# A change to a kernel

A Trainium2 kernel in raw Bass. Each change is traced through the code before it is run; then its result is given, and at the end why.

## The inputs

From the reference program:

~~~python
D_MODEL = 1024
BATCH = 1
SEQ = 256
DEPTH = 2
CHUNK = 64
EPS = 1e-6
HEAD_DIM = 64
ATTN_WIDTH = D_MODEL // 2
ATTN_HEADS = ATTN_WIDTH // HEAD_DIM
ROPE_DIM = HEAD_DIM // 4
ROPE_THETA = 500000.0
IDX_HEADS = 4
IDX_DIM = 64
IDX_SCALE = (IDX_DIM ** -0.5) * (IDX_HEADS ** -0.5)
TOPK_MAX = 256
QBLOCK = 64
CONV_WIDTH = D_MODEL // 2
CONV_GROUPS = 8
CONV_K = 3
N_BRANCH = 2
MLP_HIDDEN = 4 * D_MODEL
PROJ_SIZES = (ATTN_WIDTH, ATTN_WIDTH, ATTN_WIDTH, IDX_HEADS * IDX_DIM, IDX_DIM, IDX_HEADS,
              CONV_WIDTH, CONV_WIDTH, CONV_WIDTH, N_BRANCH * D_MODEL)
IN_COLS = sum(PROJ_SIZES)
DEPTH_2 = 1
N_HEADS_A = 8
N_KV_A = 2
GROUP_A = N_HEADS_A // N_KV_A
N_HEADS_B = 8
WINDOW = 128
WIN_BLOCK = 128
T5_BUCKETS = 32
T5_MAX_DIST = 128
GRID_W = 64
NA_ROWS = 8
NA_COLS = 16
PEER_HEADS = 8
PEER_KEYS = 128
N_EXPERTS = PEER_KEYS * PEER_KEYS
PEER_QDIM = 256
PEER_HALF = PEER_QDIM // 2
PEER_TOPK = 16
PEER_CHUNK = 128
NEG = -1e30
W_QA = N_HEADS_A * HEAD_DIM
def setup_inputs(seed=0):
    out = dict(first_inputs(seed))
    for name, value in second_inputs(seed + 1).items():
        if name != "x":
            out[name + "_2"] = value
    return out
def setup_inputs(seed=0):
    import zlib
    import numpy as np
    out = dict(_drawn_inputs(seed))
    spreads = {}
    factors = {'norm1_g_2': 4.387,
     'sink_a_2': 64.0,
     'out_norm_a_2': 58.667,
     'out_norm_b_2': 51.328,
     'final_g_2': 23.235,
     'norm2_g_2': 13.419}
    for name, (base, spread) in spreads.items():
        noise = np.random.default_rng([zlib.crc32(name.encode()), seed]).standard_normal(out[name].shape)
        drawn = base * np.exp(spread * noise) if base else spread * noise
        out[name] = __import__('jax').numpy.asarray(drawn.astype(out[name].dtype))
    for name, factor in factors.items():
        out[name] = (out[name] * factor).astype(out[name].dtype)
    return out
~~~

## The kernel

This version passes the check below. Parts that the changes do not touch are left out, as marked.

~~~python
import math
import numpy as np
from contextlib import ExitStack
import concourse.bass as bass
from concourse import mybir
F32 = mybir.dt.float32
F32R = mybir.dt.float32r
U32 = mybir.dt.uint32
ALU = mybir.AluOpType
ACT = mybir.ActivationFunctionType
AX = mybir.AxisListType
ENG = mybir.EngineType
P = 128
T, D = 256, 1024
NT, KD = T // P, D // P
LAYERS = 2
H, DH = 8, 64
W = H * DH
KW = W // P
IH = 4
# ... lines 21 to 23 left out
HID = 4 * D
KH = HID // P
# ... lines 26 to 30 left out
PH, PK, PT = 8, 128, 16
BIAS_W = T + P
T5_W = BIAS_W + P
NA_DR = 2 * ROWS - 1
ROOT_GUESS = float(0x5F3759DF)
BIG = 1e30
OUT_OF_BLOCK = -3.0e38
TAKEN = -3.4e38
# ... lines 39 to 45 stand in the diff
N_MIXER2 = 18 + KD
N_QUERY = 2 * PH
# ... lines 48 to 54 stand in the diff
    def wait(self, *marks):
        for mark in marks:
            if mark is None:
                continue
            sem, value = mark
            if isinstance(value, int):
                if self.seen.get(sem.name, 0) >= value:
                    continue
                self.seen[sem.name] = value
            self.eng.wait_ge(sem, value)
    def done(self, instruction):
        instruction.then_inc(self.sem, 1)
        self.n += 1
        return self.sem, self.n
    def go(self, marks, method, *args, **kw):
        self.wait(*marks)
# ... lines 71 to 77 stand in the diff
        def sb(c, name, shape, dt=F32):
            return c.enter_context(nc.sbuf_tensor(name, shape, dt))
        def sem(name):
            return ctx.enter_context(nc.semaphore(name))
# ... lines 82 to 88 left out
        w_lo = sb(ctx, "w_lo", [P, RING, PIECE], F32R)
        u_hi = sb(ctx, "u_hi", [P, KD, T], F32R)
# ... lines 91 to 98 stand in the diff
        one, one_r = sb(ctx, "one", [P, 1]), sb(ctx, "one_r", [P, 1], F32R)
        c_col = c_col[:, :]
        bank = [ctx.enter_context(nc.psum_tensor(f"bank{i}", [P, 512], F32)) for i in range(8)]
        landed = [sem(f"landed{i}") for i in range(RING)]
        s_hi = sem("s_hi")
        s_split = sem("s_split")
# ... lines 105 to 112 stand in the diff
        s_biased = sem("s_ada_biased")
        s_ada = sem("s_ada")
# ... lines 115 to 134 left out
        PE = Line(nc.tensor, sem("s_pe"))
        AC = Line(nc.scalar, sem("s_ac"))
        VE = Line(nc.vector, sem("s_ve"))
        lines = (PE, AC, VE)
        compute = bass.OrderedEngineSet([ENG.PE, ENG.Activation, ENG.DVE])
        V, S, M, G = nc.vector, nc.scalar, nc.tensor, nc.gpsimd
# ... lines 141 to 144 left out
        def split_hi(c):
# ... lines 146 to 149 left out
            nc.scalar.activation(w_hi[:, s, :], raw[:, s, :], ACT.Copy).then_inc(s_hi, 1)
        def split_lo(c):
            s = c % RING
            nc.vector.wait_ge(s_hi, dyn(RING) + (c + 1))
            nc.vector.tensor_tensor(w_lo[:, s, :], raw[:, s, :], w_hi[:, s, :].bitcast(F32),
                                    ALU.subtract).then_inc(s_split, 1)
# ... lines 156 to 172 left out
        def piece_b(o, rhs_hi, rhs_lo, kt=KD, parts=1, last=False, ready=None):
            s = next_piece(last)
            for part in range(parts):
                for k in range(kt):
                    if ready is not None:
                        PE.wait(*ready[k])
                    col = (part * kt + k) * P
                    i = mm3(o[part], w_hi[:, s, col:col + P], w_lo[:, s, col:col + P],
                            rhs_hi[:, k, :], rhs_lo[:, k, :], k == 0, k == kt - 1)
            return used(i)
# ... lines 183 to 193 left out
        def piece_a(o, lhs, ks, width, first, final, banks=()):
# ... lines 195 to 214 left out
        norm_late, junk_mark, got_sums = [], [None], [None]
        free = {}
        def take(i):
            PE.wait(*free.get(i, ()))
        def keep_clock(b, n):
            for _ in range(n):
                M.matmul(bank[b][:, :], one_r[:, 0:1].to_broadcast([P, P]), one_r[:, 0:1].to_broadcast([P, 512]),
                         start=True, stop=True, skip_group_check=True)
        def transposes(b, sources, marks):
            take(b)
            PE.wait(*marks)
            for j, src in enumerate(sources):
                i = M.transpose(bank[b][:, j * P:(j + 1) * P], src, ident)
            return PE.done(i)
        def split_bank(src, hi, lo, mark, extra=()):
            m = AC.go((mark, *extra), S.activation, hi, src, ACT.Copy)
            return VE.go((m, mark), V.tensor_tensor, lo, src, hi.bitcast(F32), ALU.subtract), m
        def root(ss, n, m, width=1):
# ... lines 233 to 236 left out
            VE.wait(m1)
            marks = [m] * n
# ... lines 239 to 258 left out
        def add_chunk(x, tt, n, scale=None):
            b = 2 * tt + n
            cols = x[:, tt, n * 512:(n + 1) * 512]
            if scale is None:
                m = VE.go((bank_marks[tt][n],), V.tensor_tensor, cols, cols, bank[b][:, :], ALU.add)
            else:
                m = VE.go((bank_marks[tt][n], scale[1]), V.scalar_tensor_tensor, cols, bank[b][:, :],
# ... lines 266 to 289 stand in the diff
            at["piece"] += count - 1
            for tt in range(NT):
                for n in range(2):
# ... lines 293 to 299 left out
                        if tt + n == NT:
                            i.then_inc(s_used, 1)
# ... lines 302 to 337 stand in the diff
            return [[bank[0][:, :], bank[1][:, :]], [bank[2][:, :], bank[3][:, :]]]
        SAME_GROUP = [slice(h, h + 2) for h in range(0, H, 2)]
        SAME_PARITY = [slice(h, h + 3, 2) for h in (0, 1, 4, 5)]
        def attention(tt, nk, q, k, v, bias, bias_mark, buf, o, marks, pairs, sink=None):
            p, pt = buf["p"], buf["pt"]
            mx, nm, sm, ri, es = (buf["rows"][:, j, :] for j in range(5))
            for hp in range(H // 2):
                sbank = buf["score_banks"][hp]
                take(sbank)
                PE.wait(*marks)
                for e, h in enumerate(range(H)[pairs[hp]]):
                    i = M.matmul(bank[sbank][:, e * nk:(e + 1) * nk], q(h), k(h), start=True, stop=True,
                                 skip_group_check=True)
# ... lines 351 to 380 left out
            for kt in range(nk // P):
                for g in range(2):
# ... lines 383 to 386 left out
                    src = bank[b][:, :].rearrange("p (h n) -> p h n", h=4)
# ... lines 388 to 397 left out
            PE.wait(*buf["pt_marks"].values())
# ... lines 399 to 418 left out
        ph1 = ctx.enter_context(ExitStack())
        x = sb(ph1, "x", [P, NT, D])
        xn = sb(ph1, "xn", [P, NT, D])
        space = sb(ph1, "space", [P, 4, D])
        buf = {"p": space[:, 0:2, :].rearrange("p a (h n) -> p (a h) n", n=T),
               "pt": space[:, 2:4, :].rearrange("p a (h n) -> p a h n", n=P),
               "rows": sb(ph1, "rows", [P, 5, H]), "score_banks": (0, 1, 2, 3), "turn_banks": (6, 7)}
# ... lines 426 to 440 stand in the diff
        rot = sb(ph1a, "rot", [P, 2, 2 * T])
        R, R2 = sb(ph1a, "R", [P, T])[:, :], sb(ph1a, "R2", [P, T])[:, :]
        cc = sb(ph1a, "cc", [P, 2, 2 * T])
# ... lines 444 to 451 left out
        ada_lo = y_lo[:, :, :].rearrange("p a n -> p (a n)")
        ada_row = o_sb[0:1, :, :].rearrange("p a n -> p (a n)")
# ... lines 454 to 461 stand in the diff
        load_first(0)
        nc.sync.wait_ge(s_x[1], 16)
# ... lines 464 to 477 left out
        G.wait_ge(s_x[1], 16)
        G.dma_start(hot, t5_hot).then_inc(s_t5, 16)
# ... lines 480 to 496 stand in the diff
            n = GRID_W // 8
            G.dma_start(rpb_rows[j * n:(j + 1) * n], rpb_pad.partition_broadcast(n).rearrange(
# ... lines 499 to 504 left out
        def after_tile(n):
            G.wait_ge(s_relu, n)
        def load_ada(layer, n):
            k = layer * ADA_PER_LAYER * KD + n
            if k >= ADA_RING:
                G.wait_ge(s_ada, k - ADA_RING + 1)
            G.dma_start(ada_raw[:, n % ADA_RING, :], w_ada[k]).then_inc(s_wada[n % ADA_RING], 16)
        def start_ada(layer):
            after_tile(layer * KH + 1)
        def store_ada(g):
            G.wait_ge(s_row, g + 1)
            G.dma_start(ada_dram[g:g + 1, :], ada_row).then_inc(s_stored, 16)
            G.wait_ge(s_stored, 16 * (g + 1))
            G.dma_start(ada_dram[g:g + 1, :], b_ada[g:g + 1, :], accum_op=ALU.add).then_inc(s_biased, 16)
            G.sem_inc(s_free, 1)
        G.sem_inc(s_free, 1)
# ... lines 521 to 524 left out
            if g:
                store_ada(g - 1)
# ... lines 527 to 591 stand in the diff
                    m = piece_a([[bank[0][:, :]], [bank[1][:, :]]], U, (2 * g, 2 * g + 1), 512,
                                g == 0, g == KD // 2 - 1)
                    if g < KD // 2 - 1:
                        yield
                for tt in range(NT):
                    mv = AC.go((m, got["rm"]), S.activation, v_sb[:, tt, :], bank[tt][:, :], ACT.Copy,
                               scale=rm[:, 0, tt:tt + 1])
# ... lines 599 to 601 left out
                for f in (0, 2):
                    for name in ("cC", "ch"):
# ... lines 604 to 608 left out
                        if name == "cC":
                            mc = VE.go((m, got["R"], got.get("prod")), V.tensor_tensor,
# ... lines 611 to 614 left out
                        else:
                            m = VE.go((m, mc), V.tensor_tensor, prod[:, f:f + 2, TAPS - 1:],
                                      bank[b][:, :].rearrange("p (a n) -> p a n", a=2),
                                      cc[:, 0, :].rearrange("p (a n) -> p a n", a=2), ALU.mult)
                            got["prod"] = m
# ... lines 620 to 625 stand in the diff
                    piece_b([bank[b][:, 0:T]], *U)
                    for ff in (f, f + 1):
# ... lines 628 to 635 left out
                    dst = yc[:, f:f + 2, :].rearrange("p a n -> p (a n)")
                    m = VE.go((m, m2), V.tensor_tensor, dst, dst, bank[b][:, :], ALU.mult)
# ... lines 638 to 660 stand in the diff
                        got["y"] = split_bank(yc[:, cols, :], y_hi[:, cols, :], y_lo[:, cols, :],
                                              y_marks.pop(0))
            def rope_of(name, dst, f, parts, b):
                n = parts * T
                d = dst[:, :] if name == "ik" else dst[:, f:f + 2, :].rearrange("p a n -> p (a n)")
# ... lines 666 to 672 stand in the diff
                free[b] = (m,)
                m1 = VE.go((t, got[name, f]), V.tensor_tensor, d, d, rope[:, 0, 0:n], ALU.mult)
# ... lines 675 to 680 stand in the diff
                VE.go((m,), V.tensor_tensor, rm[:, 1, :], st[:, 3, :], st[:, 3, :], ALU.mult)
                got["rm"] = VE.go((m,), V.tensor_scalar, rm[:, 2, :], st[:, 3, :], DH ** -0.5, None, ALU.mult)
                diag = score[:, 0, :].rearrange("p (t n) -> p t n", t=NT)
                for tt in range(NT):
                    m = VE.go((got["rm"],), V.tensor_scalar, diag[:, tt, :], ident, rm[:, 0, tt:tt + 1],
# ... lines 686 to 691 stand in the diff
                    i = M.matmul(bank[6][:, tt * P:(tt + 1) * P], one[:, 0:1].to_broadcast([P, P]),
                                 diag[:, tt, :], start=True, stop=True, skip_group_check=True)
                t = PE.done(i)
                m = VE.go((t,), V.tensor_copy, R, bank[6][:, 0:T])
                got["R"] = VE.go((m,), V.tensor_tensor, R2, R, R, ALU.mult)
                free[6] = (m,)
                yield
                if layer == 0:
# ... lines 700 to 702 left out
                    V.tensor_copy(t5_row, bank[7][0:H, :]).then_inc(s_t5c, 1)
                    free[7] = ((s_t5c, 1),)
# ... lines 705 to 713 stand in the diff
                                 DH ** -0.5 * IH ** -0.5, ALU.mult, ALU.mult)
# ... lines 715 to 721 stand in the diff
                    PE.wait(got["iq", 0, "r"], got["ik", 0, "r"])
                    b = (2, 3)
                    for h in range(IH):
# ... lines 725 to 728 left out
                        i = M.matmul(bank[bb][:, (h // 2) * nk:(h // 2 + 1) * nk],
                                     iqT[r0:r0 + DH, h // 2, tt * P:(tt + 1) * P],
                                     ikT[r0:r0 + DH, 0:nk], start=True, stop=True,
                                     skip_group_check=True)
# ... lines 733 to 735 left out
                    for h in range(IH):
                        src = bank[b[h % 2]][:, (h // 2) * nk:(h // 2 + 1) * nk]
                        dst = sc if h == 0 else work[:, 0, 0:nk]
# ... lines 739 to 745 left out
                    src = sc
                    for r in range(TOPK // 8):
                        m = VE.go((m,), V.max, top8[:, :], src)
                        dst = work[:, r % 2, 0:nk]
                        m = VE.go((m,), V.match_replace, dst, top8[:, :], src, TAKEN)
                        src = dst
# ... lines 752 to 766 left out
                VE.wait((s_t5w, 16))
# ... lines 768 to 789 left out
            PE.wait(*got["o"], *got["y"])
            merged, u_marks = [], []
            def split_merged(g):
                src = cc[:, g % 2, :].rearrange("p (a n) -> p a n", a=2)
# ... lines 794 to 799 left out
            for g in range(KD // 2):
# ... lines 801 to 805 left out
                mc = piece_b([bank[pc][:, 0:T], bank[pc][:, T:2 * T]], y_hi, y_lo, KW, 2)
# ... lines 807 to 809 left out
                m = VE.go((ma, got["gate"], got.get(("cc", e))), V.scalar_tensor_tensor, cc[:, e, :],
                          g0, 1.0, bank[pb][:, :], ALU.add, ALU.mult)
# ... lines 812 to 817 left out
                if g:
# ... lines 819 to 833 stand in the diff
                if not first:
# ... lines 835 to 848 left out
                nc.vector.tensor_tensor(lo, relu[:, q, :], hi.bitcast(F32), ALU.subtract).then_inc(s_act, 1)
            def down(q, tile, first):
                nc.tensor.wait_ge(s_act, tile * 3 + 3)
                s = next_piece()
                for tt in range(NT):
                    for n in range(2):
                        i = mm3(acc[tt][n], a_hi[:, q, tt * P:(tt + 1) * P],
                                a_lo[:, q, tt * P:(tt + 1) * P], w_hi[:, s, n * 512:(n + 1) * 512],
                                w_lo[:, s, n * 512:(n + 1) * 512], first, False)
                return used(i)
            def ada_piece(g, k):
                n = layer * (ADA_PER_LAYER * KD) + g * KD + k
                nc.vector.wait_ge(s_wada[k % ADA_RING],
# ... lines 862 to 867 left out
                else:
                    nc.vector.wait_ge(s_ada, n)
                    nc.vector.scalar_tensor_tensor(total, ada_raw[:, k % ADA_RING, :], c_act[:, k:k + 1], total,
                                                   ALU.mult, ALU.add).then_inc(s_ada, 1)
            def ada_split(g):
# ... lines 873 to 875 left out
                nc.scalar.activation(ada_hi, total, ACT.Copy).then_inc(s_ahi, 1)
                nc.vector.wait_ge(s_ahi, n + 1)
                nc.vector.tensor_tensor(ada_lo, total, ada_hi.bitcast(F32), ALU.subtract).then_inc(s_alo, 1)
            def ada_sum(g):
# ... lines 880 to 882 left out
                for half in range(2):
                    cols = slice(half * 512, (half + 1) * 512)
                    M.matmul(bank[6 + half][:, :], ones, ada_hi[:, cols], start=True, stop=False,
                             skip_group_check=True)
                    i = M.matmul(bank[6 + half][:, :], ones, ada_lo[:, cols], start=False, stop=True,
                                 skip_group_check=True)
# ... lines 889 to 895 left out
            tile0 = layer * KH
# ... lines 897 to 900 left out
            mlp_scale = (rm[:, 3, :], m)
            up(0, tile0 + 2)
            acc = acc_banks()
# ... lines 904 to 920 left out
            for n in range(ADA_PER_LAYER * KD, KH - 6):
                up(n % 2, tile0 + 4 + n)
                down(n % 2, tile0 + 2 + n, False)
# ... lines 924 to 954 stand in the diff
        qbT = sb(ph1b, "qbT", [P, KW, T])
        hT = sb(ph1b, "hT", [P, 4, T])
        og, junk = sb(ph1b, "og", [P, 2, W]), sb(ph1b, "junk", [P, 2, W])
        G.wait_ge(s_naw, 16 * 8)
        G.wait_ge(s_t5r, 16 * 8)
        start_ada(LAYERS - 1)
        G.dma_start(gcol[:, :, :], gain_cols).then_inc(s_gain2, 16)
        row = H * NA_DR * P
        def load_bias_b(half, h):
            G.dma_start(
                bias_b[half * GRID_W:(half + 1) * GRID_W, h, :].rearrange("p (q c) -> p q c", c=GRID_W),
                bass.AP(tensor=rpb_rows.tensor, offset=(h * NA_DR + 1 - half) * P + GRID_W - 1,
                        ap=[[row - 1, GRID_W], [P, BIAS_W // GRID_W], [1, GRID_W]])).then_inc(s_na, 16)
        def load_column(j, g, done):
            G.dma_start(acol[:, j, :], ada_dram[g:g + 1, :].rearrange("a (k p) -> p (a k)", p=P),
                        allow_slow_non_contiguous=True).then_inc(done, 16)
        G.wait_ge(s_biased, 16 * ADA_PER_LAYER)
        for j in range(2):
            load_column(j, j, s_ada1)
        for n in range(ADA_PER_LAYER * KD):
            load_ada(LAYERS - 1, n)
            if n == 6:
                G.dma_start(na_mask[:, :], na_mask_in).then_inc(s_na, 16)
                G.dma_start(sink[:, :], sinks.partition_broadcast(P)).then_inc(s_sink, 16)
# ... lines 979 to 984 left out
            if n == 2 * KD + 3:
                G.dma_start(gains_b[:, :, :], gains2.partition_broadcast(P)).then_inc(s_gain2, 16)
# ... lines 987 to 989 left out
        G.wait_ge(s_biased, 16 * ADA_GROUPS)
# ... lines 991 to 995 left out
        got = {}
# ... lines 997 to 1004 left out
        def modulated_to_u(src, marks, scaled, j, on_act):
            ready, late, marks_b = [], [], []
            VE.wait(scaled)
# ... lines 1008 to 1010 left out
            PE.wait(*marks)
# ... lines 1012 to 1044 left out
        x_marks, g_marks = [[None, None], [None, None]], [[None, None], [None, None]]
# ... lines 1046 to 1069 left out
        m1 = VE.go((m,), V.tensor_tensor, st[:, 0, :], st[:, 5, :], st[:, 6, :], ALU.add)
        m = VE.go((m,), V.tensor_tensor, st[:, 9, :], st[:, 7, :], st[:, 8, :], ALU.add)
        m1 = VE.go((m1,), V.tensor_scalar, st2[:, 1, :], st[:, 0, :], 1.0 / D, EPS, ALU.mult, ALU.add)
# ... lines 1073 to 1080 left out
        U = (u_hi, u_lo)
# ... lines 1082 to 1092 left out
        def unit(tt, kind, q, k, v, bias, bias_mark, o, ready, order, turn_banks, out_bank, limit=None):
# ... lines 1094 to 1287 left out
        for tt in range(NT):
# ... lines 1289 to 1474 left out
        with nc.Fori(0, PH, engines=compute) as h:
# ... lines 1476 to 1628 left out
        acc = [[bank[0][:, :], bank[1][:, :]], [bank[2][:, :], bank[3][:, :]]]
# ... lines 1630 to 1647 left out
        S.dma_start(g2, ada_dram[ADA_GROUPS - 1:ADA_GROUPS, :].partition_broadcast(P).rearrange("p a n -> p (a n)")).then_inc(s_back, 16)
        S.dma_start(gf, gain_out.partition_broadcast(P).rearrange("p a n -> p (a n)")).then_inc(s_back, 16)
# ... lines 1650 to 1652 left out
        M.wait_ge(s_al, PK)
        VE.wait((s_back, 48))
        marks, done = [[None, None], [None, None]], {}
# ... lines 1656 to 1673 left out
        for tt in range(NT):
            for n in range(2):
                cols = slice(n * 512, (n + 1) * 512)
                if n:
                    m1 = AC.go((m, marks[tt][n]), S.activation, yo[:, tt, cols], yo[:, tt, cols], ACT.Copy,
                               scale=st[:, 3, tt:tt + 1])
# ... lines 1680 to 1685 left out
def pieces_b(w):
    k, f = w.shape[0] // P, w.shape[1] // P
    return w.reshape(k, P, f, P).transpose(2, 1, 0, 3).reshape(f, P, k * P)
# ... lines 1689 to 1692 left out
def pieces_v(w):
    return w.reshape(KD // 2, 2, P, W).transpose(0, 2, 1, 3).reshape(KD // 2, P, PIECE)
def interleaved(up, down):
    order = [up[0], up[1]]
# ... lines 1697 to 1699 left out
def weight_stream(a):
    parts = []
# ... lines 1702 to 1709 stand in the diff
        parts += [pair.reshape(-1, P, PIECE), pieces_a(a["w_mix_out"][l]),
                  interleaved(pieces_b(a["w_mlp_up"][l]), pieces_a(a["w_mlp_down"][l]))]
# ... lines 1712 to 1717 left out
    v = a["v_experts_2"][0].reshape(PK, P, D).transpose(1, 0, 2)
    return np.concatenate(parts + [u, v])
# ... lines 1720 to 1729 stand in the diff
           ).astype(np.float32)
    ang = np.arange(T, dtype=np.float32)[:, None] * inv[None, :]
    cos, sin = np.ones((P, T), np.float32), np.zeros((P, T), np.float32)
    turn = np.zeros((P, P), np.float32)
    for f in range(P):
        d = f % DH
        if d < ROPE:
# ... lines 1737 to 1743 stand in the diff
    n = np.abs(rel)
    nf = np.maximum(n, 1).astype(np.float32)
# ... lines 1746 to 1753 left out
def na_column_mask():
# ... lines 1755 to 1757 left out
    return np.tile(np.where(seen, 0.0, -BIG).astype(np.float32), (2, 1))
def kernel(**inputs):
# ... lines 1760 to 1766 left out
    w_ada, b_ada = ada_pieces(a)
# ... lines 1768 to 1774 stand in the diff
        "conv_w": a["conv_w"].reshape(LAYERS, TAPS, KW, P).transpose(3, 0, 2, 1).reshape(
            P, LAYERS, KW * TAPS),
# ... lines 1777 to 1783 stand in the diff
        "t5_hot": t5_table_of_distance(),
# ... lines 1785 to 1793 left out
    build(nc, out=out, **args)
    r = run_bass_kernel_spmd(nc, [arrays], core_ids=[0])
    return r.results[0]["out"].reshape(1, T, D)
~~~

## The check

Each version is built for the chip and then run in the instruction-level simulator with its race detector on. The run must end, and the outputs must be finite and agree with the reference within bounds. A version can fail by a data race, a semaphore race, a deadlock, NaN or inf, wrong values, a read of memory that it has not written, or a refusal by the build. The simulator fills memory that was never written with NaN and refuses most reads of bytes that still belong to an earlier tile.

## Change 1, to the kernel above

~~~diff
--- before.py
+++ after.py
@@ -39,7 +39,7 @@
 PIECE = 1024
 RING = 4
 AHEAD = 3
-N_LAYER = 60 + 2 * KH
+N_LAYER = 59 + 2 * KH
 ADA_GROUPS = 6
 ADA_RING = 4
 ADA_PER_LAYER = ADA_GROUPS // LAYERS
@@ -48,7 +48,7 @@
 N_PIECES = LAYERS * N_LAYER + N_MIXER2 + N_QUERY + 2 * PK
 SEL_PIECES = 8
 FIRST = PH * SEL_PIECES + RING
-assert N_LAYER % RING == 0 and KH - 4 == ADA_PER_LAYER * KD + 4 and KD % ADA_RING == 0
+assert KH - 4 == ADA_PER_LAYER * KD + 4 and KD % ADA_RING == 0
 class Line:
     def __init__(self, eng, sem):
         self.eng, self.sem, self.n, self.seen = eng, sem, 0, {}
@@ -71,7 +71,7 @@
         return self.done(method(*args, **kw))
     def restart(self):
         self.n, self.seen = 0, {}
-def build(nc, stream, x_in, gains1, gains2, gain_cols, conv_w, w_ada, b_ada, c_cols, kept_in, rope_in, na_mask_in,
+def build(nc, stream, x_in, gains2, gain_cols, conv_w, w_ada, b_ada, c_cols, kept_in, rope_in, na_mask_in,
           t5_in, t5_hot, rpb_pad, sinks, sub_keys, gain_out, out):
     ctx = ExitStack()
     with ctx:
@@ -91,8 +91,10 @@
         u_lo = sb(ctx, "u_lo", [P, KD, T], F32R)
         a_hi = sb(ctx, "a_hi", [P, 2, T], F32R)
         a_lo = sb(ctx, "a_lo", [P, 2, T], F32R)
-        kept = sb(ctx, "kept", [P, 2 * P + PT])
+        kept = sb(ctx, "kept", [P, 2 * P + PT + 2 * LAYERS * KD])
         ident, iota, iota16 = kept[:, 0:P], kept[:, P:2 * P], kept[:, 2 * P:2 * P + PT]
+        gains = kept[:, 2 * P + PT:].rearrange("p (g k) -> p g k", g=2 * LAYERS)
+        first_gain = gains[:, 0, :]
         st = sb(ctx, "st", [P, 10, NT])
         rm = sb(ctx, "rm", [P, 4, NT])
         c_col, c_tmp = sb(ctx, "c_col", [P, KD]), sb(ctx, "c_tmp", [P, 2, KD])
@@ -105,8 +107,8 @@
         s_used = sem("s_used")
         s_relu = sem("s_relu")
         s_act = sem("s_act")
-        s_kept, s_gain0, s_gain, s_cw, s_rope, s_c = (sem(n) for n in (
-            "s_kept", "s_gain0", "s_gain", "s_cw", "s_rope", "s_c"))
+        s_kept, s_cw, s_rope, s_c = (sem(n) for n in (
+            "s_kept", "s_cw", "s_rope", "s_c"))
         s_t5, s_t5w, s_t5b, s_na, s_gain2, s_sink, s_naw, s_sk = (sem(n) for n in (
             "s_t5", "s_t5w", "s_t5b", "s_na", "s_gain2", "s_sink", "s_naw", "s_sk"))
         s_wada = [sem(f"s_wada{i}") for i in range(ADA_RING)]
@@ -266,24 +268,6 @@
                           scale[0][:, tt:tt + 1], cols, ALU.mult, ALU.add)
             free[b] = (m,)
             return m
-        def gain_chunk(x, gain, tt, n, *marks):
-            cols = slice(n * 512, (n + 1) * 512)
-            return VE.go(marks, V.tensor_tensor, xn[:, tt, cols], x[:, tt, cols], gain[:, cols], ALU.mult)
-        def turn_chunk(tt, n, m, ready):
-            b = (6, 7, 0, 1)[2 * tt + n]
-            i = transposes(b, [xn[:, tt, k * P:(k + 1) * P] for k in range(4 * n, 4 * n + 4)], (m, (s_kept, 16)))
-            rows = slice(tt * P, (tt + 1) * P)
-            m1 = AC.go((i,), S.activation, u_hi[:, 4 * n:4 * n + 4, rows],
-                       bank[b][:, :].rearrange("p (k n) -> p k n", k=4), ACT.Copy)
-            norm_late.append((b, n, tt, m1, i, ready))
-        def lower_next():
-            b, n, tt, m1, i, ready = norm_late.pop(0)
-            rows = slice(tt * P, (tt + 1) * P)
-            m = VE.go((m1, i), V.tensor_tensor, u_lo[:, 4 * n:4 * n + 4, rows],
-                      bank[b][:, :].rearrange("p (k n) -> p k n", k=4),
-                      u_hi[:, 4 * n:4 * n + 4, rows].bitcast(F32), ALU.subtract)
-            free[b] = (m1, m)
-            ready[tt][n] = (m1, m)
         def held_pieces(count, lhs, acc, steps, whole=False, ahead=True):
             c = at["piece"]
             next_piece(not ahead)
@@ -302,36 +286,52 @@
                     bank_marks[tt][n] = PE.done(i) if tt + n < NT else (s_used, dyn(RING) + (c + count))
                     next(steps, None)
             return list(range(c + AHEAD + 1, c + AHEAD + count))
-        def added_and_gained(count, lhs, acc, x, gain, scale=None):
-            ready, marks, gained = [[(), ()], [(), ()]], [[None, None], [None, None]], {}
-            def tile(tt, n):
-                marks[tt][n] = add_chunk(x, tt, n, scale)
-                gained[tt, n] = gain_chunk(x, gain, tt, n, marks[tt][n])
+        def added_and_turned(count, lhs, acc, x, gain, first_bank, scale=None):
+            marks, turned, ready = [[None, None], [None, None]], {}, []
+            turn_bank = (first_bank, 9 - first_bank, 6, 7, 0, 1, 2, 3)
+            def turn(k, tt):
+                if tt == 0:
+                    take(turn_bank[k])
+                PE.wait(marks[tt][k // 4], (s_kept, 16))
+                i = M.transpose(bank[turn_bank[k]][:, tt * P:(tt + 1) * P], x[:, tt, k * P:(k + 1) * P], ident)
+                if tt == NT - 1:
+                    turned[k] = PE.done(i)
+            def lower(k):
+                src = bank[turn_bank[k]][:, 0:T]
+                m1 = AC.go((turned[k],), S.activation, u_hi[:, k, :], src, ACT.Copy, scale=gain[:, k:k + 1])
+                m = VE.go((m1, turned[k]), V.scalar_tensor_tensor, u_lo[:, k, :], src, gain[:, k:k + 1],
+                          u_hi[:, k, :].bitcast(F32), ALU.mult, ALU.subtract)
+                free[turn_bank[k]] = (m1, m)
+                ready.append((m1, m))
             def steps():
-                tile(0, 0)
-                yield
-                turn_chunk(0, 0, gained[0, 0], ready)
-                tile(0, 1)
-                yield
-                turn_chunk(0, 1, gained[0, 1], ready)
+                marks[0][0] = add_chunk(x, 0, 0, scale)
+                yield
+                marks[0][1] = add_chunk(x, 0, 1, scale)
                 squares(x, space_junk, 5, marks, 0)
-                lower_next()
-                tile(1, 0)
-                yield
-                lower_next()
-                turn_chunk(1, 0, gained[1, 0], ready)
-                tile(1, 1)
+                for k in range(4):
+                    turn(k, 0)
+                yield
+                marks[1][0] = add_chunk(x, 1, 0, scale)
+                yield
+                marks[1][1] = add_chunk(x, 1, 1, scale)
                 yield
             splits = held_pieces(count, lhs, acc, steps())
-            turn_chunk(1, 1, gained[1, 1], ready)
-            lower_next()
-            lower_next()
+            for k in range(4):
+                turn(k, 1)
+            for k in range(4, 7):
+                turn(k, 0)
+            for k in range(4):
+                lower(k)
+            for k in range(4, 7):
+                turn(k, 1)
+            turn(7, 0)
+            turn(7, 1)
+            for k in range(4, KD):
+                lower(k)
             for c in splits:
                 split(c)
             got_sums[0] = squares(x, space_junk, 5, marks, 1)
-            return by_feature(ready)
-        def by_feature(ready):
-            return [ready[0][k // 4] + ready[1][k // 4] for k in range(KD)]
+            return ready
         def acc_banks():
             for b in range(4):
                 take(b)
@@ -426,15 +426,19 @@
         o_sb = sb(ph1, "o_sb", [P, NT, W])
         qT, kT = sb(ph1, "qT", [P, KW, T]), sb(ph1, "kT", [P, KW, T])
         v_sb = sb(ph1, "v_sb", [P, NT, W])
+        gains_b = sb(ph1, "gains_b", [P, 2, D])
+        gate1 = sb(ph1, "gate1", [P, D])
+        gcol = sb(ph1, "gcol", [P, 2, KD])
+        acol = sb(ph1, "acol", [P, 4, KD])
+        st2, sst = sb(ph1, "st2", [P, 6, NT]), sb(ph1, "sst", [P, 2, 6, NT])
         ph1a = ph1.enter_context(ExitStack())
-        gains = sb(ph1a, "gains", [P, 2 * LAYERS, D])
         rope = sb(ph1a, "rope", [P, 2, 2 * T])
-        turn = sb(ph1a, "turn", [P, P])
+        turn = sb(ph1a, "turn", [P, 3 * P])
         cw_all = sb(ph1a, "cw_all", [P, LAYERS, KW * TAPS])
         cw = sb(ph1a, "cw", [P, KW, TAPS])
         gate = sb(ph1a, "gate", [P, 2 * KD, T])
         iqT, ikT = sb(ph1a, "iqT", [P, 2, T]), sb(ph1a, "ikT", [P, T])
-        iwT, iw = sb(ph1a, "iwT", [P, T]), sb(ph1a, "iw", [P, NT, IH])
+        iw = sb(ph1a, "iw", [P, NT, IH])
         work = sb(ph1a, "work", [P, 2, T])
         score, sbias = sb(ph1a, "score", [P, NT, T]), sb(ph1a, "sbias", [P, NT, T])
         top8 = sb(ph1a, "top8", [P, 8])
@@ -454,8 +458,6 @@
         c_act = c_tmp[:, 1, :]
         def load_first(s):
             nc.sync.dma_start(raw[:, s, :], stream[s]).then_inc(landed[s], 16)
-        gain_row = cc[0:1, :, :].rearrange("p a n -> p (a n)")
-        nc.sync.dma_start(gain_row, gains1[0:1, :]).then_inc(s_gain0, 16)
         nc.sync.dma_start(kept[:, :], kept_in).then_inc(s_kept, 16)
         for tt in range(NT):
             nc.scalar.dma_start(x[:, tt, :], x_in[tt * P:(tt + 1) * P, :]).then_inc(s_x[tt], 16)
@@ -480,17 +482,13 @@
         G.dma_start(t5, t5_in).then_inc(s_t5, 16)
         G.dma_start(c_col, c_cols).then_inc(s_c, 16)
         G.dma_start(rope[:, :, :].rearrange("p a n -> p (a n)"), rope_in[:, 0:4 * T]).then_inc(s_rope, 16)
-        G.dma_start(turn[:, :], rope_in[:, 4 * T:4 * T + P]).then_inc(s_rope, 16)
+        G.dma_start(turn[:, :], rope_in[:, 4 * T:4 * T + 3 * P]).then_inc(s_rope, 16)
         G.dma_start(cw_all[:, :, :], conv_w).then_inc(s_cw, 16)
         nc.vector.memset(prod[:, :, 0:TAPS - 1], 0.0)
         G.wait_ge(s_t5c, 1)
         G.dma_start(t5_dram.rearrange("a (h n) -> (a h) n", h=H), t5_row).then_inc(s_t5w, 16)
         def after_piece(n):
             G.wait_ge(s_used, n)
-        for g in range(1, 2 * LAYERS):
-            after_piece(4 + 4 * g)
-            G.dma_start(gains[:, g, :], gains1[g:g + 1, :].partition_broadcast(P).rearrange(
-                "p a n -> p (a n)")).then_inc(s_gain, 16)
         G.wait_ge(s_t5w, 16)
         for j in range(8):
             after_piece(20 + 2 * j)
@@ -527,65 +525,57 @@
         store_ada(ADA_PER_LAYER - 1)
         x_marks = [[(s_x[tt], 16)] * 2 for tt in range(NT)]
         space_junk = work[:, :, :].rearrange("p a n -> p (a n)")
-        u_ready = [[(), ()], [(), ()]]
         ones = VE.go((), V.memset, one[:, :], 1.0)
         ones = VE.go((ones,), V.tensor_copy, one_r[:, :], one[:, :])
         PE.wait(ones)
-        keep_clock(4, 3)
-        PE.wait((s_gain0, 16))
-        for n in range(2):
-            i = M.matmul(bank[2 + n][:, :], one[0:1, 0:1].to_broadcast([1, P]), gain_row[:, n * 512:(n + 1) * 512],
-                         start=True, stop=True)
-        spread = PE.done(i)
-        gained = [[None, None], [None, None]]
-        for n in range(2):
-            for tt in range(NT):
-                cols = slice(n * 512, (n + 1) * 512)
-                gained[tt][n] = VE.go((spread, x_marks[tt][n]), V.tensor_tensor, xn[:, tt, cols], x[:, tt, cols],
-                                      bank[2 + n][:, :], ALU.mult)
-            free[2 + n] = (gained[0][n], gained[1][n])
-        for tt in range(NT):
-            turn_chunk(tt, 0, gained[tt][0], u_ready)
+        keep_clock(4, 20)
         split_hi(0)
-        for tt in range(NT):
-            turn_chunk(tt, 1, gained[tt][1], u_ready)
-        lower_next(), lower_next()
         split_lo(0)
-        lower_next(), lower_next()
-        u_ready = by_feature(u_ready)
+        u_ready = []
+        for k, b in enumerate((0, 1, 2, 3, 5, 6, 7, 0)):
+            if k == KD - 1:
+                keep_clock(4, 2)
+            i = transposes(b, [x[:, tt, k * P:(k + 1) * P] for tt in range(NT)], (*x_marks[0], *x_marks[1], (s_kept, 16)))
+            m1 = AC.go((i, (s_kept, 16)), S.activation, u_hi[:, k, :], bank[b][:, 0:T], ACT.Copy,
+                       scale=first_gain[:, k:k + 1])
+            m = VE.go((m1, i, (s_kept, 16)), V.scalar_tensor_tensor, u_lo[:, k, :], bank[b][:, 0:T],
+                      first_gain[:, k:k + 1], u_hi[:, k, :].bitcast(F32), ALU.mult, ALU.subtract)
+            free[b] = (m1, m)
+            u_ready.append((m1, m))
         for c in range(1, AHEAD):
             split(c)
         for tt in range(NT):
             got_sums[0] = squares(x, space_junk, 5, x_marks, tt)
         for layer in range(LAYERS):
-            cw_m = VE.go(((s_cw, 16),), V.tensor_copy, cw[:, :, :].rearrange("p a b -> p (a b)"),
-                         cw_all[:, layer, :])
             U = (u_hi, u_lo)
             got = {}
             def main_part():
-                take(4)
-                m = piece_b([bank[4][:, 0:T]], *U, ready=u_ready)
-                got["iwT"] = AC.go((m,), S.activation, iwT[0:32, :], bank[4][0:32, 0:T], ACT.Copy)
-                free[4] = (got["iwT"],)
-                yield
                 plan = [("iq", iqT, 0, 2), ("ik", ikT, 0, 1), ("k", kT, 0, 2), ("k", kT, 2, 2),
                         ("q", qT, 0, 2), ("q", qT, 2, 2)]
                 for n, (name, dst, f, parts) in enumerate(plan):
                     b = 5 - n % 2
                     take(b)
                     for e in range(parts):
-                        m = piece_b([bank[b][:, e * T:(e + 1) * T]], *U)
+                        m = piece_b([bank[b][:, e * T:(e + 1) * T]], *U, ready=u_ready if n + e == 0 else None)
                         if e < parts - 1:
                             yield
-                    d = dst[:, :] if name == "ik" else dst[:, f:f + 2, :].rearrange("p a n -> p (a n)")
-                    if name in ("ik", "k"):
+                    d = dst[:, f:f + parts, :].rearrange("p a n -> p (a n)") if name != "ik" else None
+                    if name == "ik":
+                        got["iwT"] = AC.go((m,), S.activation, ikT[DH:DH + 32, :], bank[b][DH:DH + 32, 0:T], ACT.Copy)
+                        ik_m = m
+                    elif name == "k":
+                        if f == 0:
+                            ik_m = VE.go((ik_m, got["R"], got["iwT"]), V.tensor_tensor, ikT[0:DH, :], bank[4][0:DH, 0:T],
+                                         R[0:DH, :], ALU.mult)
+                            got["ik", 0], free[4] = ik_m, (ik_m,)
                         m = VE.go((m, got["R"]), V.tensor_tensor, d.rearrange("p (a n) -> p a n", a=parts),
                                   bank[b][:, 0:parts * T].rearrange("p (a n) -> p a n", a=parts),
                                   R.unsqueeze(1).to_broadcast([P, parts, T]), ALU.mult)
                     else:
                         m = AC.go((m,), S.activation, d, bank[b][:, 0:parts * T], ACT.Copy)
-                    free[b] = (m,)
-                    got[name, f] = m
+                    if name != "ik":
+                        free[b] = (m,)
+                        got[name, f] = m
                     yield
                 take(0), take(1)
                 for g in range(KD // 2):
@@ -620,6 +610,8 @@
                             free[b] = (m,)
                         yield
                 y_marks = []
+                cw_m = VE.go(((s_cw, 16),), V.tensor_copy, cw[:, :, :].rearrange("p a b -> p (a b)"),
+                             cw_all[:, layer, :])
                 for f in (0, 2):
                     b = 4 + f // 2
                     take(b)
@@ -638,23 +630,28 @@
                     free[b] = (m,)
                     y_marks.append(m)
                     yield
+                def sigmoid_part(f, m):
+                    got["gate"] = AC.go((m,), S.activation, gate[:, f:f + 2, :], gate[:, f:f + 2, :], ACT.Tanh,
+                                        scale=0.5)
                 for f in range(0, 2 * KD, 2):
                     b = 4 + (f // 2) % 2
                     take(b)
                     piece_b([bank[b][:, 0:T]], *U)
+                    if f:
+                        sigmoid_part(f - 2, m)
                     yield
                     m = piece_b([bank[b][:, T:2 * T]], *U)
                     m = VE.go((m,), V.tensor_tensor, gate[:, f:f + 2, :],
                               bank[b][:, :].rearrange("p (a n) -> p a n", a=2),
                               R.unsqueeze(1).to_broadcast([P, 2, T]), ALU.mult)
                     free[b] = (m,)
-                    m = AC.go((m,), S.activation, gate[:, f:f + 2, :], gate[:, f:f + 2, :], ACT.Tanh, scale=0.5)
-                    got["gate"] = m
+                    if f == 2 * KD - 2:
+                        sigmoid_part(f, m)
                     if layer == 0 and f == 0:
-                        m = AC.go(((s_c, 16),), S.activation, c_tmp[:, 0, :], c_col, ACT.Tanh, scale=0.5)
-                        m = VE.go((m, (s_c, 16)), V.scalar_tensor_tensor, c_act, c_tmp[:, 0, :], 1.0, c_col,
+                        mc = AC.go(((s_c, 16),), S.activation, c_tmp[:, 0, :], c_col, ACT.Tanh, scale=0.5)
+                        mc = VE.go((mc, (s_c, 16)), V.scalar_tensor_tensor, c_act, c_tmp[:, 0, :], 1.0, c_col,
                                   ALU.add, ALU.mult)
-                        VE.go((m,), V.tensor_scalar, c_act, c_act, 0.5, None, ALU.mult)
+                        VE.go((mc,), V.tensor_scalar, c_act, c_act, 0.5, None, ALU.mult)
                     yield
                     if f in (2, 4):
                         cols = slice(f - 2, f)
@@ -666,7 +663,7 @@
                 PE.wait(got[name, f], (s_rope, 32))
                 VE.wait((s_rope, 32))
                 take(b)
-                t = PE.done(M.matmul(bank[b][:, 0:n], turn[:, :], d, start=True, stop=True))
+                t = PE.done(M.matmul(bank[b][:, 0:n], turn[:, 0:P], d, start=True, stop=True))
                 r = rot[:, b - 6, 0:n]
                 m = VE.go((t, got.get(("rot", b))), V.tensor_tensor, r, bank[b][:, 0:n],
                           rope[:, 1, 0:n], ALU.mult)
@@ -675,6 +672,22 @@
                 m = VE.go((m, m1), V.tensor_tensor, d, d, r, ALU.add)
                 got["rot", b] = m
                 got[name, f, "r"] = m
+            def rope_of_ik():
+                b = 6
+                PE.wait(got["ik", 0], got["iw"], (s_rope, 32))
+                VE.wait((s_rope, 32))
+                take(b)
+                for j in range(2):
+                    i = M.matmul(bank[b][:, j * T:(j + 1) * T], turn[0:DH, (1 + j) * P:(2 + j) * P], ikT[0:DH, :],
+                                 start=True, stop=True, skip_group_check=True)
+                t = PE.done(i)
+                r = rot[:, 0, 0:T]
+                m = VE.go((t, got.get(("rot", b))), V.tensor_tensor, r, bank[b][:, 0:T], rope[:, 1, 0:T], ALU.mult)
+                m1 = VE.go((t,), V.tensor_tensor, ikT[:, :], bank[b][:, T:2 * T], rope[:, 0, 0:T], ALU.mult)
+                free[b] = (m, m1)
+                m = VE.go((m, m1), V.tensor_tensor, ikT[:, :], ikT[:, :], r, ALU.add)
+                got["rot", b] = m
+                got["ik", 0, "r"] = m
             def side_part():
                 m = token_roots(got_sums[0])
                 VE.go((m,), V.tensor_copy, rm[:, 0, :], st[:, 3, :])
@@ -686,6 +699,7 @@
                               None, ALU.mult)
                 yield
                 yield
+                yield
                 take(6)
                 PE.wait(m)
                 for tt in range(NT):
@@ -705,9 +719,9 @@
                 take(6)
                 PE.wait(got["iwT"])
                 for tt in range(NT):
-                    i = M.transpose(bank[6][:, tt * 32:tt * 32 + 32], iwT[0:32, tt * P:(tt + 1) * P],
-                                    ident[0:32, 0:32])
-                t = PE.done(i)
+                    i = M.transpose(bank[6][:, tt * 32:tt * 32 + 32], ikT[DH:DH + 32, tt * P:(tt + 1) * P],
+                                    ident[DH:DH + 32, DH:DH + 32])
+                t = got["iw"] = PE.done(i)
                 for tt in range(NT):
                     iw_m = VE.go((t, got["rm"]), V.tensor_scalar, iw[:, tt, :],
                                  bank[6][:, tt * 32:tt * 32 + IH], rm[:, 1, tt:tt + 1],
@@ -715,7 +729,7 @@
                 free[6] = (iw_m,)
                 rope_of("iq", iqT, 0, 2, 7)
                 yield
-                rope_of("ik", ikT, 0, 1, 6)
+                rope_of_ik()
                 yield
                 for tt in range(NT):
                     nk = (tt + 1) * P
@@ -819,15 +833,14 @@
                     split_merged(g - 1)
             split_merged(KD // 2 - 1)
             acc = acc_banks()
-            held = 3
+            held = 2
             for k in range(KD - held):
                 PE.wait(*u_marks[k // 2])
                 piece_a(acc, U, (k,), D, k == 0, False)
             PE.wait(*u_marks[-1], *u_marks[-2])
-            VE.wait((s_gain, 48))
-            u_ready = added_and_gained(
+            u_ready = added_and_turned(
                 held, lambda j, tt: [u[:, KD - held + j, tt * P:(tt + 1) * P] for u in U], acc, x,
-                gains[:, LAYERS + layer, :])
+                gains[:, LAYERS + layer, :], 4)
             take(4), take(5)
             def up(q, tile, first=False, own=None):
                 hi, lo = own or (a_hi[:, q, :], a_lo[:, q, :])
@@ -924,31 +937,30 @@
             for q in range(2):
                 up(q, tile0 + KH - 2 + q, own=(o_hi[:, q, :], o_lo[:, q, :]))
             down(0, tile0 + KH - 4, False)
+            if layer < LAYERS - 1:
+                down(1, tile0 + KH - 3, False)
             nc.tensor.wait_ge(s_act, (tile0 + KH) * 3)
             for b in (4, 5):
                 free[b] = ((s_act, (layer + 1) * KH * 3),)
             for b in (6, 7):
                 free[b] = ((s_row, (layer + 1) * ADA_PER_LAYER),)
             last_tiles = [(a_hi, a_lo, 1), (o_hi, o_lo, 0), (o_hi, o_lo, 1)]
-            last_downs = (3, lambda j, tt: [a[:, last_tiles[j][2], tt * P:(tt + 1) * P] for a in last_tiles[j][0:2]],
+            if layer < LAYERS - 1:
+                last_tiles.pop(0)
+            last_downs = (len(last_tiles), lambda j, tt: [a[:, last_tiles[j][2], tt * P:(tt + 1) * P] for a in last_tiles[j][0:2]],
                           acc)
             nc.scalar.wait_ge(s_free, (layer + 1) * ADA_PER_LAYER + 1)
             if layer < LAYERS - 1:
-                u_ready = added_and_gained(*last_downs, x, gains[:, layer + 1, :], mlp_scale)
+                u_ready = added_and_turned(*last_downs, x, gains[:, layer + 1, :], 5, mlp_scale)
                 assert at["piece"] == (layer + 1) * N_LAYER
         ph1a.close()
         ph1b = ph1.enter_context(ExitStack())
-        gains_b = sb(ph1b, "gains_b", [P, 2, D])
-        gate1 = sb(ph1b, "gate1", [P, D])
-        gcol = sb(ph1b, "gcol", [P, 2, KD])
-        acol = sb(ph1b, "acol", [P, 4, KD])
-        st2, sst = sb(ph1b, "st2", [P, 6, NT]), sb(ph1b, "sst", [P, 2, 6, NT])
         mx_hi, mx_lo = sb(ph1b, "mx_hi", [P, KD, T], F32R), sb(ph1b, "mx_lo", [P, KD, T], F32R)
         p2 = sb(ph1b, "p2", [P, H, T])
-        ob_sb = sb(ph1b, "ob_sb", [P, NT, W])
         bias_a, bias_b = sb(ph1b, "bias_a", [P, H, BIAS_W]), sb(ph1b, "bias_b", [P, H, BIAS_W])
         na_mask = sb(ph1b, "na_mask", [P, GRID_W])
         sink = sb(ph1b, "sink", [P, H])
+        ob_sb = sb(ph1b, "ob_sb", [P, NT, W])
         rows2 = sb(ph1b, "rows2", [P, 5, H])
         kaT, vaT = sb(ph1b, "kaT", [P, T]), sb(ph1b, "vaT", [P, T])
         va = sb(ph1b, "va", [P, NT, P])
@@ -1702,8 +1714,7 @@
     cuts = np.cumsum([W, W, W, IH * DH, DH, IH, W, W, W, 2 * D])
     for l in range(LAYERS):
         q, k, v, iq, ik, iw, cb, cc, ch, g = np.split(a["w_in"][l], cuts[:-1], axis=1)
-        parts += [pieces_b(np.concatenate([iw, np.zeros((D, P - IH), np.float32)], 1)), pieces_b(iq),
-                  pieces_b(np.concatenate([ik, ik], 1)), pieces_b(k), pieces_b(q), pieces_v(v)]
+        parts += [pieces_b(iq), pieces_b(np.concatenate([ik, iw, np.zeros((D, P - DH - IH), np.float32)], 1)), pieces_b(k), pieces_b(q), pieces_v(v)]
         cc, ch = pieces_b(cc), pieces_b(ch)
         parts += [cc[0:2], ch[0:2], cc[2:4], ch[2:4], pieces_b(cb), pieces_b(g)]
         pair = np.stack([pieces_b4(a["w_attn_out"][l]), pieces_b4(a["w_conv_out"][l])], 1)
@@ -1720,10 +1731,10 @@
 def ada_pieces(a):
     w = a["w_ada_2"][0].reshape(KD, P, ADA_GROUPS, D).transpose(2, 0, 1, 3)
     return w.reshape(ADA_GROUPS * KD, P, D), a["b_ada_2"][0].reshape(ADA_GROUPS, D)
-def kept_table():
+def kept_table(gains):
     row = np.arange(P, dtype=np.float32)
     return np.concatenate([np.eye(P, dtype=np.float32), np.tile(row, (P, 1)),
-                           np.tile(row[:PT], (P, 1))], 1)
+                           np.tile(row[:PT], (P, 1)), gains.reshape(2 * LAYERS * KD, P).T], 1)
 def rope_table():
     half = ROPE // 2
     inv = (1.0 / (np.float32(ROPE_THETA) ** (np.arange(0, ROPE, 2, dtype=np.float32) / ROPE))
@@ -1737,7 +1748,10 @@
             cos[f] = np.cos(ang[:, d % half])
             sin[f] = np.sin(ang[:, d % half]) * (-1.0 if d < half else 1.0)
             turn[f + half if d < half else f - half, f] = 1.0
-    return np.concatenate([cos, cos, sin, sin, turn], 1)
+    twice = np.zeros((P, 2 * P), np.float32)
+    twice[0:DH, 0:P] = np.tile(turn[0:DH, 0:DH], (1, 2))
+    twice[0:DH, P:2 * P] = np.tile(np.eye(DH, dtype=np.float32), (1, 2))
+    return np.concatenate([cos, cos, sin, sin, turn, twice], 1)
 def t5_table_of_distance():
     rel = np.arange(T5_W) - (T - 1)
     half, exact = T5_BUCKETS // 2, T5_BUCKETS // 4
@@ -1768,7 +1782,6 @@
     arrays = {
         "stream": weight_stream(a),
         "x_in": a["x"][0],
-        "gains1": np.concatenate([a["norm_mix"], a["norm_mlp"]]),
         "gains2": np.concatenate([a["norm_final"][None],
                                   np.concatenate([a["out_norm_a_2"], a["out_norm_b_2"]], 1)]),
         "gain_cols": np.stack([a["norm1_g_2"][0], a["norm2_g_2"][0]]).reshape(2, KD, P).transpose(2, 0, 1),
@@ -1777,7 +1790,7 @@
         "w_ada": w_ada,
         "b_ada": b_ada,
         "c_cols": a["c_2"][0].reshape(KD, P).T,
-        "kept_in": kept_table(),
+        "kept_in": kept_table(np.concatenate([a["norm_mix"], a["norm_mlp"]])),
         "rope_in": rope_table(),
         "na_mask_in": na_column_mask(),
         "t5_in": t5,
~~~

### Trace

1. Hunks in order.
- Constants: N_LAYER falls from 124 to 123, and the `N_LAYER % RING` assert goes.
- `gains1`, `s_gain0` and `s_gain` go. Gains become 32 columns of `kept`.
- `gain_chunk`, `turn_chunk` and `lower_next` go. `added_and_turned` transposes `x` and scales by a per-partition gain.
- Six ph1b tiles move to ph1, `iwT` goes, and `turn` grows to 3P columns.
- The prologue uses banks 0,1,2,3,5,6,7,0.
- `main_part` merges iw into the ik piece, and `cw_m` moves. The Tanh of `gate` is delayed by one pair.
- `rope_of_ik` is new, and `side_part` gets one more yield.
- `held` becomes 2, with one more `down` in layer 0.
- ph1b: `ob_sb` moves behind `sink`.
- Host tables follow.

2. Piece count. Per layer the stream holds iq 2, ik 1, k 4, q 4, v 4, cc/ch 8, cb 4, g 16, pairs 8, out 8. That is 59, plus 64 for the MLP: 123. `main_part` consumes iq 2 and ik 1, matching. The mix stage takes 6+2 = 8. In the layer 0 MLP tail, `down(0, KH-4)`, `down(1, KH-3)` and two held pieces follow the stream order; layer 1 keeps three held. The visible slot is `c % RING`, so 123 mod 4 does no visible harm. The expert loop now begins at piece 288 rather than 290; its slot arithmetic is left out.

3. Gain layout. `gains.reshape(2*LAYERS*KD, P).T` puts gain g, feature kP+p at row p, column g*8+k, and the view `"p (g k) -> p g k"` reads exactly that. Index 0 is norm_mix[0], `LAYERS + layer` is norm_mlp, and `layer + 1` is norm_mix[1]. Writer: the `kept_in` DMA. PE, AC and VE each wait for (s_kept, 16) in the prologue before the first use. The removed `s_gain` waits have no visible reader left.

4. Prologue. For k=0, `transposes` writes bank 0 columns 0–255, AC reads it with `scale=first_gain[:, k:k+1]`, and VE reads after `m1`. AC and VE thus never share a bank in time. For k=7, bank 0 returns: `take(0)` waits for `(m1, m)` of k=0. `keep_clock` writes bank 4 only from PE, and `one_r` is covered by `PE.wait(ones)`. The VE instruction has one PSUM input, one SBUF tensor and a [P,1] scalar, which is legal. It yields x·gain − hi, the right low part.

5. `added_and_turned`, mix stage: turn banks 4,5,6,7,0,1,2,3. There are four yields and four `next` calls. Call 1 adds (0,0); call 2 adds (0,1) and turns k=0..3 of tile 0 into banks 4–7, while held matmuls write 2 and 3; calls 3 and 4 add (1,0) and (1,1). Afterwards k=4..6 take banks 0–2, whose `free` is the add mark, and k=7 takes bank 3 after add (1,1). Does turn(k,1) write a bank still being read? `lower(k)` waits for `turned[k]`, set only at tt=1, so no.

6. Is `u_hi` overwritten while the held matmuls read `u[:, KD - held + j, ...]`? `lower` waits for `turned[k]`, whose transpose follows every held matmul on PE. The Trainium skill's tensor-engine page says matmuls start and complete in program order. The overwrite is ordered. At the MLP end the banks are 5,4,6,7,…; 4 and 5 are freed by s_act, 6 and 7 by s_row, both set before the call.

7. iq/ik/k. n=0 uses bank 5, n=1 bank 4. At n=1 AC copies bank 4 rows 64–95 to `ikT[DH:DH + 32]`, without setting `free[4]`. At n=2 VE computes `ikT[0:DH]` from bank 4 after `got["iwT"]`, then sets `free[4]`; n=3 does `take(4)` after that in emission. AC and VE reads are ordered, and so is the next PE write.

8. Does `got["R"]` exist by then? Formerly main step 4 (ik) needed it and the side made it in its step 3. Now main step 5 (k end) needs it and the side makes it in step 4. The relation is unchanged under step-by-step interleaving; the driver lines are left out. `got["iwT"]` comes at main step 3 and `got["ik", 0]` at step 5, and the side's `rope_of_ik` is no earlier than step 6.

9. iw transposes: input `ikT[64:96]`, identity `ident[64:96, 64:96]`, same start partition, output [128,32]. Columns 0–3 are iw, since the weights are ik(64), iw(4), zeros(60). Then `rope_of_ik` does `take(6)`, which is `iw_m`, and two K=64 matmuls fill columns 0–255 and 256–511. Each is a lone group, so the second start clears only bits and leaves the first's data, as the PSUM page states. Table: `twice` holds the turn block and the identity, each doubled over 128 outputs, so both halves of `ikT` get the rotated ik.

10. Does VE's write of all `ikT` clobber iw before PE reads it? `m1` waits `t`, a later PE instruction than the transposes. AC's write was waited on by VE at `ik_m`. Rows 96–127 are written by `m1` before the add reads them. In layer 1, AC's write waits a PE mark later than the layer 0 score matmuls, which themselves waited for VE's last write. The order is complete.

11. Delayed Tanh. At f, `sigmoid_part(f - 2, m)` precedes the new `m`, and the c_act block now uses `mc`, so `m` is still the gate mark. The last pair runs at f=14. `got["gate"]` is the last AC mark, and ScalarE is strict FIFO. `cw_m` now precedes the conv taps within the same function.

12. Overlay. In bytes from the old ph1a base, the tail after `cc` began at 58080; from the new base it begins at 41696, because 16384 of gains left and turn +1024 offsets iwT −1024. DMA-loaded ph1b tiles: bias_a is now 24576–36864, over the end of ikT, iw, work, score, sbias, top8, rot and part of R; formerly it lay over iwT through part of R. bias_b, na_mask and sink end at 49440, tail offset 7744; formerly 66176, offset 8096. So early DMA reaches less of the unseen tail. The only newly covered tile is `ikT`, last read in layer 1's scores, before the MLP tiles that `start_ada(LAYERS - 1)` awaits. `gains_b`, `gate1`, `gcol` and `acol` now overlay nothing of ph1a. Moving `ob_sb` behind `sink` is what keeps the early DMA to less of the tail; it lies at tail 7744–11840, a compute tile.

13. Space: the ph1a stage shrinks by about 3.6 KB, the ph1b stage grows by 128 bytes of `kept`. The total cannot be formed.

14. Forecast: no fault follows from the printed lines. The riskiest new access is VE's full rewrite of `ikT` holding iw, closed by `m1 = VE.go((t,), ...)` with `PE.wait(got["ik", 0], got["iw"], ...)`. The residual doubt lies in unseen aliases in the ph1a tail, the interleaving driver and the shifted ring phase. A pass is expected.

Verdict before the run: it passes the check (chance of passing: 80 in 100).

### Result

The version passed the check.

## Why change 1 passed

A near version failed with a data race:

~~~text
RaceCondition: Single-core race (core 0)
WRITE(gate) without proper synchronization with prior op WRITE(gcol) that updates s_gain2 to 16, but this WRITE only waited on s_gain2 >= 0. Both are SDMA packets (numbered per (queue, engine) ring, over the whole run, in the order their producers registered them): prior is packets on SWDGE queue 0 (qPoolDynamic) engines 0,1,2,3,4,5,6,7,8,9,10,11,12,13,14,15 (#53 on engine 0); current is packets on SWDGE queue 0 (qPoolDynamic) engines 0,1,2,3,4,5,6,7,8,9,10,11,12,13,14,15 (#57 on engine 0): same ring (engine 0), but no packet from #53 up to (not including) #57 carries DMB or WB, and a bit on t [cut]
[cut]
~~~

From that version to this one:

~~~diff
--- before.py
+++ after.py
@@ -427,4 +427,9 @@
         qT, kT = sb(ph1, "qT", [P, KW, T]), sb(ph1, "kT", [P, KW, T])
         v_sb = sb(ph1, "v_sb", [P, NT, W])
+        gains_b = sb(ph1, "gains_b", [P, 2, D])
+        gate1 = sb(ph1, "gate1", [P, D])
+        gcol = sb(ph1, "gcol", [P, 2, KD])
+        acol = sb(ph1, "acol", [P, 4, KD])
+        st2, sst = sb(ph1, "st2", [P, 6, NT]), sb(ph1, "sst", [P, 2, 6, NT])
         ph1a = ph1.enter_context(ExitStack())
         rope = sb(ph1a, "rope", [P, 2, 2 * T])
@@ -951,15 +956,10 @@
         ph1a.close()
         ph1b = ph1.enter_context(ExitStack())
-        gains_b = sb(ph1b, "gains_b", [P, 2, D])
-        gate1 = sb(ph1b, "gate1", [P, D])
-        gcol = sb(ph1b, "gcol", [P, 2, KD])
-        acol = sb(ph1b, "acol", [P, 4, KD])
-        st2, sst = sb(ph1b, "st2", [P, 6, NT]), sb(ph1b, "sst", [P, 2, 6, NT])
         mx_hi, mx_lo = sb(ph1b, "mx_hi", [P, KD, T], F32R), sb(ph1b, "mx_lo", [P, KD, T], F32R)
         p2 = sb(ph1b, "p2", [P, H, T])
-        ob_sb = sb(ph1b, "ob_sb", [P, NT, W])
         bias_a, bias_b = sb(ph1b, "bias_a", [P, H, BIAS_W]), sb(ph1b, "bias_b", [P, H, BIAS_W])
         na_mask = sb(ph1b, "na_mask", [P, GRID_W])
         sink = sb(ph1b, "sink", [P, H])
+        ob_sb = sb(ph1b, "ob_sb", [P, NT, W])
         rows2 = sb(ph1b, "rows2", [P, 5, H])
         kaT, vaT = sb(ph1b, "kaT", [P, T]), sb(ph1b, "vaT", [P, T])
~~~

The place most likely to break was the overlay of ph1b on ph1a once the 16384-byte `gains` left ph1a. Before the change `gains_b`, `gate1`, `gcol` and `acol` lay over `gains`.

In the near version they still opened ph1b. Counted from the ph1a base, `gcol` stood at 12288 to 12352, while `gate` stood at 5792 to 22176 (`rope` 4096, `turn` 1536, `cw_all` 96, `cw` 48 and 16 of padding before it).

The message names a Pool-queue write to `gate` that waited on `s_gain2 >= 0` after the `gcol` load. No printed DMA names `gate`. The likely writer is `load_ada` through `ada_raw`, whose definition is left out; its four slots of 1024 floats take 16 KiB, exactly the size of `gate`.

The deciding rule comes from the message and from the Trainium skill's DMA page: one ring does not by itself order the writes of two DMAs; the ordering a kernel author has is the completion semaphore.

Here `gcol = sb(ph1, "gcol", [P, 2, KD])` and its neighbours sit in ph1, before `ph1a` is entered, so they share no byte with `gate`. What then covers `gate` is `mx_hi`, `mx_lo` and `p2`; the first ph1b tile that a printed DMA loads, `bias_b`, starts at 36864.

On a chip. No chip run of this version is shown, and a pass in the simulator leaves that open.

The trace in hindsight. The forecast was right. Step 12 decided it: the tiles moved to ph1 "now overlay nothing of ph1a". It did not name `gate` as the danger that this removes.

Step 12 is false in "part of R". `R` runs from 35552 to 36576 and `bias_a` ends at 36864, so all of `R` and 288 bytes of `R2` are covered. It is false again in "formerly it lay over iwT through part of R": `bias_a` then ended at 53600, past the end of `R` at 52960, inside `R2`.

Steps 2, 8 and 12 leaned on left-out lines. The pass settles, for the simulator, the doubts over the ring phase, the driver and the aliases in the tail.

To carry over. When a tile is removed from a scope whose bytes a later scope reuses, recompute every later offset and check which DMA-loaded tiles now lie over bytes that another DMA still writes, aliases included.
